# A change to a kernel

A Trainium2 kernel in raw Bass. Each change is traced through the code before it is run; then its result is given, and at the end why.

## The inputs

From the reference program:

~~~python
D_MODEL = 1024
BATCH = 1
SEQ = 1024
DEPTH = 1
N_HEADS = 8
N_KV_HEADS = 2
HEAD_DIM = 64
ATTN_WIDTH = N_HEADS * HEAD_DIM
CONV_CH = D_MODEL - ATTN_WIDTH
N_IDX_HEADS = 8
IDX_DIM = 64
TOPK_MAX = 256
CONV_K = 31
D_FF = 4 * D_MODEL
ROPE_THETA = 500000.0
Q_BLOCK = 128
EPS = 1e-6
SPLITS = (ATTN_WIDTH, N_KV_HEADS * HEAD_DIM, N_KV_HEADS * HEAD_DIM,
          N_IDX_HEADS * IDX_DIM, IDX_DIM, N_IDX_HEADS, 2 * CONV_CH)
D_IN = ATTN_WIDTH + 4 * N_KV_HEADS * HEAD_DIM // 2 + N_IDX_HEADS * IDX_DIM + IDX_DIM + N_IDX_HEADS + 2 * CONV_CH
CHUNK = 64
MIX_WIDTH = D_MODEL
POOL_WIDTH = D_MODEL // 2
POOL_GROUPS = 4
POOL_GROUP_DIM = POOL_WIDTH // POOL_GROUPS
POOL_WINDOWS = (2, 4, 8, 16)
GDN_WIDTH = MIX_WIDTH - POOL_WIDTH
GDN_HEADS = 4
GDN_HEAD_DIM = GDN_WIDTH // GDN_HEADS
CONV_WIDTH = 4
D_FF_2 = 4 * D_MODEL
IN_WIDTH = POOL_WIDTH + 4 * GDN_WIDTH + 2 * GDN_HEADS
_drawn_inputs = setup_inputs
def setup_inputs(seed=0):
    out = dict(first_inputs(seed))
    for name, value in second_inputs(seed + 1).items():
        if name != "x":
            out[name + "_2"] = value
    return out
def setup_inputs(seed=0):
    import zlib
    import numpy as np
    out = dict(_drawn_inputs(seed))
    spreads = {}
    factors = {'b_ada': 3.071,
     'g_mix': 8.0,
     'conv_b': 30.944,
     'conv_norm_g': 23.09,
     'conv_norm_b': 43.07,
     'g_mlp': 5.419,
     'norm_mix_2': 3.5,
     'gdn_norm_2': 22.654,
     'norm_mlp_2': 11.621,
     'norm_final_2': 7.854,
     'pool_scale_2': 3.428}
    for name, (base, spread) in spreads.items():
        noise = np.random.default_rng([zlib.crc32(name.encode()), seed]).standard_normal(out[name].shape)
        drawn = base * np.exp(spread * noise) if base else spread * noise
        out[name] = __import__('jax').numpy.asarray(drawn.astype(out[name].dtype))
    for name, factor in factors.items():
        out[name] = (out[name] * factor).astype(out[name].dtype)
    return out
~~~

## The kernel

This version passes the check below. Parts that the changes do not touch are left out, as marked.

~~~python
import math
from contextlib import ExitStack
import numpy as np
import concourse.bass as bass
from concourse import mybir
ACT = mybir.ActivationFunctionType
ALU = mybir.AluOpType
F32 = mybir.dt.float32
F32R = mybir.dt.float32r
BF16 = mybir.dt.bfloat16
I32 = mybir.dt.int32
I16 = mybir.dt.int16
U16 = mybir.dt.uint16
S = 1024
# ... lines 15 to 37 left out
FREQ = [1.0, 0.1939227432012558, 0.03760603070259094, 0.007292664609849453, 0.0014142135623842478,
        0.00027424818836152554, 5.3182957344688475e-05, 1.0313385246263351e-05]
N_O1 = 19
# ... lines 41 to 47 left out
class Queue:
    def __init__(self, sem):
        self.sem = sem
        self.ops = []
        self.at = 0.0
        self.ends = []
    def put(self, fn, after, us=0.1):
        self.at = max(self.at, ended(after, self)) + us
        self.ops.append((fn, after))
        self.ends.append(self.at)
        return (self, len(self.ops) - 1)
class Slot:
    def __init__(self, sem):
        self.sem = sem
        self.n = 0
        self.ends = {}
class Buffers:
    def __init__(self, n):
        self.idle = list(range(n))
        self.last = [[] for _ in range(n)]
    def take(self):
        while not self.idle:
            yield lambda: self.idle
        k = min(self.idle, key=lambda k: ended(self.last[k]))
        self.idle.remove(k)
        return k
    def give(self, k, *last):
        self.last[k] = flat(last)
        self.idle.append(k)
def ended(after, q=None):
    return max([who.ends[n] + (0.22 if who is q else 0.13) for who, n in flat(after)], default=0.0)
def together(threads, fresh):
    live = []
    def step(n):
        t = live[n]
        try:
            t[2] = next(t[0])
        except StopIteration:
            live.remove(t)
    def start(t):
        if callable(t[2]):
            return -1.0 if t[2]() else math.inf
        q, after = t[2][0:2]
        return max(q.at, ended(after, q))
    def rank(t):
        return t[1] if callable(t[2]) or len(t[2]) < 3 else t[2][2]
    threads = list(threads)
    while threads or live:
        for g, r in threads:
            live.append([g, r, None])
            step(len(live) - 1)
        threads = fresh[:]
        fresh.clear()
        if threads or not live:
            continue
        starts = [start(t) for t in live]
        first = min(starts)
        assert first < math.inf
        step(min((rank(t), s, n) for n, (t, s) in enumerate(zip(live, starts)) if s <= first + 0.2)[2])
        threads += fresh
        fresh.clear()
# ... lines 109 to 118 left out
def program(nc, A, out, dump=None):
    ctx = ExitStack()
    with ctx:
        sem = lambda name: ctx.enter_context(nc.semaphore(name))
        PE, AC, DV, PO, SP = (Queue(sem(n)) for n in ("s_pe", "s_act", "s_dve", "s_pool", "s_sp"))
        base = (nc.sbuf_base + 31) // 32 * 32
        KB = 1024
        def at(name, kb, shape, dt=F32):
            return nc.alloc_sbuf_tensor_at(name, shape, dt, offset=base + int(kb * KB))
        ps = ctx.enter_context(nc.psum_tensor("ps", [128, 4096], F32))
        def size(a):
            return math.prod(a.shape[1:])
        def small_type(a):
            return a.dtype in (BF16, I16, U16)
        def ts(q, o, i, s1, s2, op0, op1, *after, acc=None):
            n = size(o)
            us = 0.06 + n * (0.0011 if q is PO or i.name == "ps" else 0.00055)
            if acc is not None:
                return q.put(lambda e: e.tensor_scalar(o, i, s1, s2, op0, op1, accum_out=acc), flat(after), us + 0.13)
            if op1 is None:
                return q.put(lambda e: e.tensor_scalar(o, i, s1, None, op0), flat(after), us)
            return q.put(lambda e: e.tensor_scalar(o, i, s1, s2, op0, op1), flat(after), us)
        def tt(q, o, a, b, op, *after):
            us = 0.06 + size(o) * (0.165 if op == ALU.pow else 0.00225 if q is PO else 0.00105)
            return q.put(lambda e: e.tensor_tensor(o, a, b, op), flat(after), us)
        def stt(q, o, a, s, b, op0, op1, *after):
            return q.put(lambda e: e.scalar_tensor_tensor(out=o, in0=a, scalar=s, in1=b, op0=op0, op1=op1), flat(after),
                         0.06 + 0.00105 * size(o))
        def ttr(q, o, a, b, init, op0, op1, acc, *after):
            return q.put(lambda e: e.tensor_tensor_reduce(o, a, b, 1.0, init, op0, op1, acc), flat(after), 0.1 + 0.00105 * size(o))
        def cp(q, o, i, *after):
            return q.put(lambda e: e.tensor_copy(o, i), flat(after), 0.06 + 0.00105 * size(o))
        def act(o, i, f, *after, **kw):
            us = 0.2 + 0.00075 * size(o) + (0.2 if "accum_out" in kw else 0.0)
            return AC.put(lambda e: e.activation(o, i, f, **kw), flat(after), us)
        def mm(o, w, x, start, stop, *after):
            us = max(size(x), 64) * (0.00042 if x.dtype == F32R else 0.00168)
            return PE.put(lambda e: e.matmul(o, w, x, start=start, stop=stop), flat(after), us)
        def tr(o, i, idn, *after):
            return PE.put(lambda e: e.transpose(o, i, idn), flat(after), 0.11)
# ... lines 159 to 165 stand in the diff
        def memset(q, o, v, *after):
            return q.put(lambda e: e.memset(o, v), flat(after), 0.06 + 0.0003 * size(o))
        def bank(b, n=1):
            return ps[:, 512 * b:512 * (b + n)]
        vec = at("vec", 0, [128, NVEC])
# ... lines 171 to 173 left out
        WRAW, WHL, HH, Z = 5, 13, 45, 109
# ... lines 175 to 192 left out
        d_vec, d_cst, d_c, d_pos = (Slot(sem(n)) for n in ("d_vec", "d_cst", "d_c", "d_pos"))
        d_x = [Slot(sem(f"d_x{i}")) for i in range(8)]
        d_ada = [Slot(sem(f"d_ada{i}")) for i in range(4)]
        d_raw = [Slot(sem(f"d_raw{i}")) for i in range(2)]
        d_out = Slot(sem("d_out"))
        pairs = Buffers(4)
        class Weights:
            def __init__(self):
                self.n = len(STREAM)
                self.loaded = []
                self.split = []
                self.freed = {}
# ... lines 205 to 210 stand in the diff
                if N_P2 <= i < N_O2:
                    return (i - N_P2) % 2
                return (i - N_O1) % 4 if i < N_P2 else (i - N_O2) % 4
            def load(self, n):
                for i in range(len(self.loaded), min(n, self.limit)):
                    self.loaded.append(dma(raw[i % 2][:, :, :], A["w"][STREAM[i]], d_raw[i % 2],
                                           self.split[i - 2] if i >= 2 else None))
            def upto(self, n):
                for i in range(len(self.split), min(n, self.n)):
                    self.load(i + 1)
                    k = self.slot(i)
                    s, r = whl[k], raw[i % 2]
                    before = [self.held[k], self.freed[self.user[k]] if self.user[k] is not None else None]
                    self.user[k] = i
# ... lines 225 to 231 stand in the diff
            def free(self, i, tok):
                self.freed[i] = tok
        W = Weights()
        def gemm_steps(o, w, x, kts, first, last, *after):
            hi, lo, split = w
            tok = None
            todo = []
            for wk, xk in kts:
                for wp, xp in ((hi, x[0]), (hi, x[1]), (lo, x[0])):
                    for half in range(2):
                        todo.append((wp[:, wk], xp[:, xk, 512 * half:512 * (half + 1)], half))
            for n, (wp, xp, half) in enumerate(todo):
                tok = mm(o[:, 512 * half:512 * (half + 1)], wp, xp, first and n < 2, last and n >= len(todo) - 2,
                         *([split, *after] if n == 0 else []))
                yield 0.216
            return tok
        def finish(steps):
            while True:
# ... lines 250 to 345 left out
        for i in range(8):
# ... lines 347 to 360 left out
            if i < 2:
                lo = stt(DV, Hlo[:, i, :], s[:, :], mod[:, i:i + 1], Hhi[:, i, :].bitcast(F32), ALU.add, ALU.subtract, hi)
            else:
                a = ts(PO, s[:, :], s[:, :], 1.0, mod[:, i:i + 1], ALU.mult, ALU.add, hi)
                lo = tt(PO, Hlo[:, i, :], s[:, :], Hhi[:, i, :].bitcast(F32), ALU.subtract, a)
# ... lines 366 to 369 left out
        W.limit = W.n
# ... lines 371 to 375 left out
        a0 = act(ang[:, :], posi[:, :], ACT.Copy, t_pos, t_cst, scale=c("freq"))
        a1 = ts(DV, rt[0][:, :], ang[:, :], 1.0 / (2 * math.pi), MAGIC, ALU.mult, ALU.add, a0, t_dg)
        a1 = ts(DV, rt[0][:, :], rt[0][:, :], MAGIC, None, ALU.subtract, None, a1)
        for k in (C1, C2, C3):
            a1 = stt(DV, ang[:, :], rt[0][:, :], -k, ang[:, :], ALU.mult, ALU.add, a1)
        a1 = ts(DV, ang[:, :], ang[:, :], LIM, -LIM, ALU.min, ALU.max, a1)
        t_sin = act(sinT[:, :], ang[:, :], ACT.Sin, a1, scale=c("sgn"))
        a2 = act(rt[1][:, :], ang[:, :], ACT.Abs, a1)
        a2 = ts(DV, rt[1][:, :], rt[1][:, :], -1.0, math.pi / 2, ALU.mult, ALU.add, a2)
        t_cos = act(cosT[:, :], rt[1][:, :], ACT.Sin, a2)
        qi = at("qi", Z, [128, 4, 768])
        KHi, KLi = (at(n, Z + 16 + 4 * i, [128, 1024], F32R) for i, n in enumerate(("KHi", "KLi")))
        acc = [at(f"acc{i}", Z + 24 + 4 * i, [128, 1024]) for i in range(2)]
        q = at("q", Z, [128, 4, 1024])
        KH = [at(f"KH{g}", Z + 16 + 8 * g, [128, 1024], F32R) for g in range(2)]
        KL = [at(f"KL{g}", Z + 20 + 8 * g, [128, 1024], F32R) for g in range(2)]
        glu = [at(f"glu{j}", Z + 32 + j * 4.125, [128, 1056]) for j in range(4)]
        W2 = WHL + 16
        yv = [at("y0", Z + 48.5, [128, 1024])] + [at(f"y{j}", Z + 32 + (j - 1) * 4.125, [128, 1024]) for j in (1, 2)] + [at("y3", W2 + 8, [128, 1024])]
        NKEY = 128 * 33
        hik = at("hik", Z + 52.5, [128, NKEY], I16)
# ... lines 397 to 402 stand in the diff
        signs_out = [at(f"so{i}", W2 + 8 + 2 * i, [128, 1024], BF16) for i in range(2)]
        PT = [at(f"PT{i}", W2 + 2 + 2 * i, [128, 4, 128]) for i in range(3)]
        early_P = [at(f"eP{i}", HH + 48 + i, [128, 256]) for i in range(3)]
# ... lines 406 to 413 stand in the diff
        t_first = [None] * 4
        def first_product(n, kt, m):
            part, x = ((0, Hhi), (1, Hhi), (0, Hlo))[m]
            for half in range(2):
                t_first[n] = mm(bank(2 * n + half), w4[n][part][:, kt], x[:, kt, 512 * half:512 * half + 512], kt == 0 and m == 0,
# ... lines 419 to 427 left out
        for n in range(4):
            W.free(n, t_first[n])
        pairs.idle.clear()
        xfree = t_h
        hold = []
        hold.append(t_first)
        def rope(o, src, t0, src_tok, *after, rows=128):
            n = 1024 - t0
            k = yield from rots.take()
            yield DV, [src_tok, t_cos, *after]
            w = rot[k][0:rows, 0:n]
            src = src[0:rows]
            a = DV.put(lambda e: e.stream_shuffle(w, src, SWAP), flat([src_tok, rots.last[k], hold]), 0.06 + 0.00105 * n)
            b = tt(DV, o, src, cosT[0:rows, t0:1024], ALU.mult, src_tok, t_cos, *after)
            s = tt(PO, w, w, sinT[0:rows, t0:1024], ALU.mult, a, t_sin)
            yield DV, [s]
# ... lines 444 to 478 stand in the diff
            yield AC, [t]
            a_tok[j] = act(glu[j][:, 32:], bank(2 * p, 2), ACT.Copy, t, xfree)
            pairs.give(p, a_tok[j])
        def gate(j, p, t):
            k = yield from rots.take()
            yield AC, [t]
            b = act(rot[k][:, :], bank(2 * p, 2), ACT.Sigmoid, t, rots.last[k], hold)
            pairs.give(p, b)
            yield DV, [b]
            glu_tok[j] = tt(DV, glu[j][:, 32:], glu[j][:, 32:], rot[k][:, :], ALU.mult, a_tok[j], b)
            rots.give(k, glu_tok[j])
# ... lines 490 to 493 left out
        def conv_products():
            for j in range(3):
                yield lambda: j in glu_tok
                for k in range(1, 31):
                    yield lambda: len(prods) < 2
                    r = yield from rots.take()
# ... lines 500 to 507 left out
        def conv_pool():
            for j in range(3):
# ... lines 510 to 512 left out
                a = ts(PO, y[:, :], glu[j][:, 2:1026], v("conv_w", 31 * j), v("conv_b", j), ALU.mult, ALU.add, after)
                for k in range(1, 31):
# ... lines 515 to 517 left out
                    a = tt(PO, y[:, :], y[:, :], rot[r][:, :], ALU.add, a, m)
                    rots.give(r, a)
                y_tok[j] = a
        def conv_dve():
            yield lambda: 3 in glu_tok and len(signs_done) == 2
            a, y = None, yv[3]
            for k in range(31):
                yield DV, [glu_tok[3]]
                src, w = glu[3][:, 2 + k:1026 + k], v("conv_w", 93 + k)
                if k == 0:
                    a = ts(DV, y[:, :], src, w, v("conv_b", 3), ALU.mult, ALU.add, glu_tok[3], pads, hold, signs_done)
                else:
                    a = stt(DV, y[:, :], src, w, y[:, :], ALU.mult, ALU.add, a)
            y_tok[3] = a
        def key(p, t):
# ... lines 533 to 550 stand in the diff
            p = yield from pairs.take()
            yield PE, [a]
            o = bank(2 * p, 2)
# ... lines 554 to 566 stand in the diff
                n += 4
                if then is key:
                    yield lambda: "scores" in done
                p = yield from pairs.take()
                W.upto(min(n + 2, N_O1))
                t = yield from paced(gemm_steps(bank(2 * p, 2), W.get(n), (Hhi, Hlo), [(k, k) for k in range(8)], True, True, free[p]))
                W.free(n, t)
                fresh.append((then(*arg, p, t), 1))
            done["proj"] = t
# ... lines 576 to 579 left out
        t_key, t_qs = {}, {}
        def split_high(k, src, sl, *after):
            return [act(QS[k][0:64, 0:8:2, :], src[0:64, :, sl], ACT.Copy, *after, qs_free[k]),
                    act(QS[k][64:128, 1:8:2, :], src[64:128, :, sl], ACT.Copy, *after, qs_free[k])]
        def split_low(k, src, sl, hi):
            s = QS[k]
            return hi + [tt(DV, s[64:128, 0:8:2, :], src[0:64, :, sl], s[0:64, 0:8:2, :].bitcast(F32), ALU.subtract, hi[0]),
# ... lines 587 to 602 left out
        def scores():
            yield lambda: len(t_qr) == 4 and t_ws
            qr = [t_qr[n] for n in range(4)]
            yield AC, qr
            t_qs[7] = split_high(1, qi, slice(640, 768), qr, xfree, t_cos, t_sin)
            yield DV, t_qs[7]
            t_qs[7] = split_low(1, qi, slice(640, 768), t_qs[7])
            for i in (7, 6, 5, 4, 3, 2):
                n = 128 * (i + 1)
                k = i % 2
                s = yield from accs.take()
                x = acc[s]
                wait = []
                def add(h, a, p):
                    yield DV, [a]
                    if h == 0:
                        t = ts(DV, x[:, 0:n], bank(2 * p, 2)[:, 0:n], ws[:, i - 2, 0:1], 0.0, ALU.mult, ALU.add, a, t_ws, accs.last[s])
                    else:
                        t = stt(DV, x[:, 0:n], bank(2 * p, 2)[:, 0:n], ws[:, i - 2, h:h + 1], x[:, 0:n], ALU.mult, ALU.add, a, sums_of[0])
                    sums_of[0] = t
                    pairs.give(p, t)
                sums_of = [None]
                for h in range(8):
                    p = yield from pairs.take()
                    yield PE, [t_qs[i], t_ki, free[p]]
                    o = bank(2 * p, 2)
                    for c0 in range(0, n, 512):
                        c1 = min(n, c0 + 512)
                        mm(o[:, c0:c1], QS[k][:, h, :], KHi[:, c0:c1], True, False, t_qs[i], t_ki, free[p])
                        m = mm(o[:, c0:c1], QS[k][:, h, :], KLi[:, c0:c1], False, True)
                    wait.append((h, act(o[:, 0:n], o[:, 0:n], ACT.Relu, m, scale=0.125), p))
                    sl = slice(128 * (i - 3), 128 * (i - 2))
                    if h == 1 and i > 2:
                        t_qs[i - 1] = split_high((i - 1) % 2, qi, sl, qr, xfree, t_cos, t_sin)
                    if len(wait) > 1:
                        yield from add(*wait.pop(0))
                    if h == 3 and i > 2:
                        t_qs[i - 1] = split_low((i - 1) % 2, qi, sl, t_qs[i - 1])
                qs_free[k] = [m]
                yield from add(*wait.pop(0))
                fresh.append((sortable(i, s, sums_of[0]), 1))
            done["scores"] = [qs_free[0], qs_free[1]]
        SIGNS, COUNTS = ((7,), (6,)), ((2, 3), (4, 5))
# ... lines 646 to 655 left out
        def select(tiles, signs):
# ... lines 657 to 723 left out
            t_l = ts(DV, part(lack), part(need), -1.0, None, ALU.mult, None, t_need)
            for i in tiles:
                n = 128 * (i + 1)
                r = yield from rots.take()
                yield DV, rots.last[r]
                e, s = (rot[r][:, 512 * k:512 * (k + 1)].bitcast(U16)[:, 0:n] for k in range(2))
                g = rot[r][:, 512:1024].bitcast(BF16)[:, 0:n]
                a = ts(DV, e, span(hik, i), col(PA, i), None, ALU.is_equal, None, tA, keys[i], rots.last[r], hold)
# ... lines 732 to 735 left out
                a = ts(DV, g, span(hik, i), col(PA, i), NEG, ALU.is_le, ALU.mult, b)
                a = stt(DV, g, span(lok, i), col(PB, i), g, ALU.is_le, ALU.mult, a)
                t_mb[i] = stt(DV, span(mb, i), e, 0.0, g, ALU.is_equal, ALU.mult, a)
                rots.give(r, t_mb[i])
        mx, nb, sums, rec = sm(8), sm(8), sm(16), sm(8)
        units = [(i, h) for i in range(8) for h in range(8)]
        t_mix = []
# ... lines 743 to 748 stand in the diff
            pt_bank = [free[Tp], free[Tp]]
            st, sf = {}, {}
# ... lines 751 to 757 stand in the diff
                i, h = units[u]
                n = 128 * (i + 1)
                p = yield from pairs.take()
                yield PE, [t_qs[i], t_k[h // 4], free[p]]
                o = bank(2 * p, 2)
                for c0 in range(0, n, 512):
                    c1 = min(n, c0 + 512)
                    mm(o[:, c0:c1], QS[i % 2][:, h, :], KH[h // 4][:, c0:c1], True, False, t_qs[i], t_k[h // 4], free[p])
                    t = mm(o[:, c0:c1], QS[i % 2][:, h, :], KL[h // 4][:, c0:c1], False, True)
# ... lines 767 to 769 left out
            def peak(u):
                i, h = units[u]
                n = 128 * (i + 1)
                P, Sm = (early_P, early_S) if i < 2 else (late_P, late_S)
# ... lines 774 to 777 left out
                m = c("causal")[:, 256 - n:256] if i < 2 else mb[:, koff[i]:koff[i] + n]
                s, pb = Sm[u % 2][:, 0:n], P[u % len(P)][:, 0:n]
                a = ttr(DV, s, bank(2 * p, 2)[:, 0:n], m, NEG, ALU.add, ALU.max, mx[:, h:h + 1],
                        t, t_cst if i < 2 else t_mb[i], sf.get(("Sm", u % 2, i < 2)), t_h_read)
# ... lines 782 to 788 stand in the diff
                st[u, "exp"] = e
            def turn(u, j0):
                i, h = units[u]
                P = early_P if i < 2 else late_P
                pb = P[u % len(P)]
# ... lines 794 to 798 left out
                for j in range(j0, j1):
                    t = tr(o[:, 128 * (j - j0):128 * (j - j0 + 1)], pb[:, 128 * j:128 * (j + 1)], ident, st[u, "exp"], pt_bank[g % 2])
                a = act(PT[g % 3][:, 0:j1 - j0, :], o[:, 0:128 * (j1 - j0)].rearrange("p (j c) -> p j c", c=128),
                        ACT.Copy, t, pt_free[g % 3], hold)
                pt_bank[g % 2] = [a]
                st[u, "pt", j0] = g, a
                sf["P", u % len(P), i < 2] = t
            def pv(u, j0):
# ... lines 807 to 810 left out
                rows = slice(64 * (h % 2), 64 * (h % 2) + 64)
# ... lines 812 to 822 left out
            def outputs(i, t):
# ... lines 824 to 827 left out
                a = DV.put(lambda e: e.reciprocal(rec, sums[:, k:k + 8]), [st[8 * i + h, "exp"] for h in range(8)])
                sf["rec", i % 2] = a
                wide, bc = rot[r][:, 0:512], rot[r][:, 512:1024]
                a = cp(DV, wide.rearrange("p (h d) -> p h d", d=64), rec.unsqueeze(2).to_broadcast([128, 8, 64]), a, rots.last[r], hold)
                p = yield from pairs.take()
# ... lines 833 to 836 left out
                yield AC, [m]
                a = act(bc, b, ACT.Copy, m, rots.last[r])
                pairs.give(p, a)
                yield DV, [a, t]
                a = tt(DV, o, o, bc, ALU.mult, a, t)
                rots.give(r, a)
                sl = slice(128 * i, 128 * i + 128)
                ov = o.rearrange("p (j c) -> p j c", c=128)
                yield AC, [a]
                hi = act(Hhi[:, 0:4, sl], ov, ACT.Copy, a, t_h_read)
                yield DV, [hi]
# ... lines 848 to 854 stand in the diff
            yield from qk(0)
            yield from peak(0)
            yield from qk(1)
            for u in range(64):
                i, h = units[u]
                if u + 1 < 64:
                    yield from peak(u + 1)
# ... lines 862 to 868 stand in the diff
                    low(i + 1)
                for j0 in (0, 4):
                    if j0 <= i:
                        yield from turn(u, j0)
# ... lines 873 to 876 left out
            done["att"] = [st[63, "qk"][1], st[63, "exp"], t_mix[-1], t_qs[7], pt_free, pt_bank, o_free, sf["Sm", 0, False], sf["Sm", 1, False],
                           [t_mb[i] for i in t_mb]]
            pairs.give(Op, o_free)
            pairs.give(Tp, pt_bank)
# ... lines 881 to 884 left out
        def conv_norm():
            yield lambda: "proj" in done and len(y_tok) == 4
            t_h_read = done["proj"]
# ... lines 888 to 898 left out
            for j in range(4):
                yield DV, [b]
                t.append(stt(DV, yv[j][:, :], o, -1.0 / 512, yv[j][:, :], ALU.mult, ALU.add, b, y_tok[j]))
                s = act(lsq[(j + 1) % 2][:, :] if j else lsum[:, :], yv[j][:, :], ACT.Square, t[j], t_h_read, t_cv.get(j - 2), b)
                if j:
                    yield DV, [s]
                    s = tt(DV, lsum[:, :], lsum[:, :], lsq[(j + 1) % 2][:, :], ALU.add, s, t_cv.get(j - 1))
# ... lines 906 to 913 left out
                t[j] = tt(DV, yv[j][:, :], yv[j][:, :], o, ALU.mult, a)
            pairs.give(p, t)
            for j in range(4):
                yield AC, [t[j]]
# ... lines 918 to 924 stand in the diff
        for j in range(4):
            lo = tt(PO if j % 2 else DV, Hlo[:, 4 + j, :], yv[j][:, :], Hhi[:, 4 + j, :].bitcast(F32), ALU.subtract, t_cv["hi", j], t_att)
            t_mix.append([t_cv["hi", j], lo])
        conv_all = [y_tok[j] for j in range(4)]
        W.held[2] = [pt for pt in (t_att, jnk_free)]
        W.held[3] = [conv_all, t_mix, t_att]
        W.upto(N_O1 + 2)
        XT = at("XT", Z, [128, 8, 1024])
        t_xt = [dma(XT[:, i, :], A["x"][i], d_x[i], t_att if i >= 4 else t_qs[7]) for i in range(8)]
        ada = [at(f"adb{i}", Z + kb, [128, 1024]) for i, kb in enumerate((60.75, 64.75, 81, 85))]
        cs2 = at("cs2", Z + 93, [128, 1024])
        a = dma(cs2[:, :], A["c"].to_broadcast([128, 1024]), d_c, t_att, conv_all)
# ... lines 937 to 940 left out
        def modulations():
            loaded = 0
            for n, j in enumerate(mods):
                while loaded < min(32, n + (3 if n < 21 else 2)):
# ... lines 945 to 951 left out
        def square_sums(acc_, sq, *after):
            last = {0: [], 1: []}
# ... lines 954 to 971 left out
        def output(n0, t_in, ready, drain, halves):
            for hf in range(2):
                sl = slice(512 * hf, 512 * hf + 512)
                for i in range(8):
# ... lines 976 to 978 left out
                    hi, lo, split = W.get(n)
# ... lines 980 to 998 left out
        def norm1(hf):
# ... lines 1000 to 1003 left out
            for i in range(8):
# ... lines 1005 to 1012 left out
                if PO.at < DV.at:
                    a = ts(PO, s[:, :], s[:, :], 1.0, mod[:, 24 + i:25 + i], ALU.mult, ALU.add, hi)
                    lo = tt(PO, Hlo[:, i, sl], s[:, :], Hhi[:, i, sl].bitcast(F32), ALU.subtract, a)
                else:
                    yield DV, [hi]
                    lo = stt(DV, Hlo[:, i, sl], s[:, :], mod[:, 24 + i:25 + i], Hhi[:, i, sl].bitcast(F32), ALU.add, ALU.subtract, hi, t_half[hf])
# ... lines 1019 to 1025 left out
        def mlp(n0, t_in, start, t_res, scale, drain, cap, by_half):
# ... lines 1027 to 1036 left out
            def up(f, p, hf):
                n = chunk["up", f // 2] + f % 2
                hi, lo, split = W.get(n)
# ... lines 1040 to 1049 left out
            def hidden(f, p, t):
# ... lines 1051 to 1065 left out
                if DV.at < PO.at - 1.0:
                    yield DV, [hi]
                    lo = tt(DV, Ulo[u][:, :], r[:, :], Uhi[u][:, :].bitcast(F32), ALU.subtract, hi)
                else:
                    lo = tt(PO, Ulo[u][:, :], r[:, :], Uhi[u][:, :].bitcast(F32), ALU.subtract, hi)
                r_free[f] = lo
                u_tok[f] = [hi, lo]
            def down(g):
# ... lines 1074 to 1077 left out
                for sl in HALVES if g == 15 and by_half else (slice(0, 1024),):
                    for d in range(8):
# ... lines 1080 to 1083 left out
                        for j in range(2):
                            hi, lo, split = ws_[j]
# ... lines 1086 to 1121 left out
        def main1():
            yield from output(N_O1, t_in1, lambda i: 16 + i in t_mod, drain1, t_half)
# ... lines 1124 to 1138 left out
        d_sp = [Slot(sem(f"d_sp{i}")) for i in range(8)]
        t_in2, t_spill, sq_tok, t_gg = [], [], [], []
        def next_rows(d, a):
            if not t_gg:
                old = [t_x1[0, 1], t_h2[1][7], t_mod[47]]
# ... lines 1144 to 1146 left out
            lo = stt(DV, Hlo[:, d, :], XT[:, d, :], gg[:, d:d + 1], Hhi[:, d, :].bitcast(F32), ALU.mult, ALU.subtract, hi)
# ... lines 1148 to 1161 left out
        (_, KN), (_, KTp), (_, QT), (_, VN), (QD2, QD) = (
            heads4(n, 8 * i) for i, n in enumerate(("KN", "KTp", "QT", "VN", "QD")))
# ... lines 1164 to 1179 left out
        d_cst2, d_wpool = Slot(sem("d_cst2")), Slot(sem("d_wpool"))
# ... lines 1181 to 1204 left out
        def inv_norm(h, src, sq, scale, bias, *after):
            r = rn[rn_n[0] % 4]
            old = rn_free[rn_n[0] % 4]
# ... lines 1208 to 1218 left out
        def prep_natural(kind, h):
            def go():
                src, dst = (KTp[h], KN[h]) if kind == "k" else (QT[h], QD[h])
                o, old, s = job_banks()
# ... lines 1223 to 1231 left out
        def prep_turn(kind, h):
            def go():
                src, dst = (KN[h], KTp[h]) if kind == "k" else (QD[h], QT[h])
                o, old, s = job_banks()
# ... lines 1236 to 1242 left out
        def prep_decayed(h):
            def go():
                o, old, s = job_banks()
# ... lines 1246 to 1250 left out
        def prep_value(h):
            def go():
                o, old, s = job_banks()
# ... lines 1254 to 1259 left out
        def gates():
            o, old, s = job_banks()
# ... lines 1262 to 1285 left out
        def cumulate():
            o, old, s = job_banks()
# ... lines 1288 to 1301 left out
        SILUZ = [at(f"siluz{j}", Z + 4 * j, [128, 1024]) for j in range(4)]
# ... lines 1303 to 1305 left out
        def pool(g):
# ... lines 1307 to 1311 left out
            for s in range(g + 1):
                dst = padd[s % 2]
# ... lines 1314 to 1323 left out
            def product():
                o, old, s = job_banks()
# ... lines 1326 to 1334 left out
        def norms2():
            o, old, s = job_banks()
# ... lines 1337 to 1398 left out
        def delta(p):
            heads = (2 * p, 2 * p + 1)
            pend = []
            def rest_of(it, h, g, gc, t_d, t_qk):
                DT = scr[0] if it % 2 == 0 else scr[2]
# ... lines 1404 to 1416 left out
            for h in heads:
                for g in range(2):
                    DT = scr[0] if it % 2 == 0 else scr[2]
# ... lines 1420 to 1463 left out
            for g in range(2):
                sl = slice(4 * g, 4 * g + 4)
                S_ = []
                for i, h in enumerate(heads):
                    La, Lb, Qf = sets[i]
                    N = KTp[h][:, sl, :]
                    old = [lt[i], tok["DT", 0], tok["DT", 1], tok["gmt"]] if i == 0 else [lt[i], r, q]
# ... lines 1471 to 1518 left out
            t_v, t_S, t_o, t_read = [bf[4]], [bf[5]], [bf[6]], {}
# ... lines 1520 to 1583 left out
        def gate_out(h):
            o, old, s = job_banks()
# ... lines 1586 to 1589 left out
            lo = tt(PO, Hlo[:, 4 + h, :], SILUZ[h][:, :], Hhi[:, 4 + h, :].bitcast(F32), ALU.subtract, hi)
# ... lines 1591 to 1609 left out
        for g in range(4):
            hi = act(Hhi[:, g, :], pout[g][:, :], ACT.Copy, tok["pout", g], tok["gemm"])
            lo = tt(PO, Hlo[:, g, :], pout[g][:, :], Hhi[:, g, :].bitcast(F32), ALU.subtract, hi)
# ... lines 1613 to 1615 left out
        d_xt = [Slot(sem(f"d_xt{i}")) for i in range(8)]
        rbc = at("rbc", Z + 84, [128, 1024])
        o, old, s = job_banks()
# ... lines 1619 to 1627 left out
        W.held[2] = W.held[3] = [pair_end[1], tok["scr"], tok["gemm"], [tok["pout", g] for g in range(4)], tok["xread"]]
# ... lines 1629 to 1641 left out
        def split4(hf):
            sl = HALVES[hf]
            for i in range(8):
# ... lines 1645 to 1648 left out
                lo = stt(DV, Hlo[:, i, sl], XT[:, i, sl], v("norm_mlp_2", i), Hhi[:, i, sl].bitcast(F32), ALU.mult, ALU.subtract, hi)
# ... lines 1650 to 1692 left out
        for dst, ap in tail:
            last = [(q, len(q.ops) - 1) for q in (PE, AC, DV, PO) if q.ops]
            dma(dst, ap, d_out, last)
        needed = {}
        for q in queues:
            for _, after in q.ops:
                for who, n in after:
                    if isinstance(who, Queue):
                        needed.setdefault(who.sem.name, set()).add(n)
        rank = {k: {n: r + 1 for r, n in enumerate(sorted(s))} for k, s in needed.items()}
        def emit(q, e):
            seen = {}
            mine = rank.get(q.sem.name, {})
            for n, (fn, after) in enumerate(q.ops):
                for who, m in after:
                    val = rank[who.sem.name][m] if isinstance(who, Queue) else m
                    if seen.get(who.sem.name, 0) < val:
                        e.wait_ge(who.sem, val)
                        seen[who.sem.name] = val
                ins = fn(e)
                if n in mine:
                    ins.then_inc(q.sem, 1)
        with nc.Block() as block:
            @block.sync
            def _(e):
                emit(SP, e)
                e.wait_ge(d_out.sem, d_out.n)
            @block.tensor
            def _(e):
                emit(PE, e)
            @block.scalar
            def _(e):
                emit(AC, e)
            @block.vector
            def _(e):
                emit(DV, e)
            @block.gpsimd
            def _(e):
                emit(PO, e)
def constants():
    k = np.zeros((128, NCST), np.float32)
    def put(name, a):
        at, n = CST[name]
        k[:, at:at + n] = a
# ... lines 1737 to 1745 stand in the diff
    put("after", i > j)
    put("future", np.where(j < i, NEG, 0.0))
    put("m64", (i // 64 == j // 64) & (i % 64 < 32) & (j % 64 >= 32))
    put("m128", (i < 64) & (j >= 64))
    put("block", i // 32 == j // 32)
    put("strict", j[:, 0:32] > i % 32)
    put("eye", j[:, 0:32] == i % 32)
    put("count", 1.0 / (1.0 + j[:, 0:16]) + 0.0 * i)
    return k
def layout(inp):
    g = {n: np.asarray(a) for n, a in inp.items()}
    f = np.float32
    def cols(a):
        return np.ascontiguousarray(a.reshape(-1, 128).T)
    parts = []
    for name in VEC:
        a = g[name]
        a = a[0] if a.ndim > 1 else a
        if name in ("conv_w", "conv_w_2"):
            taps, ch = a.shape
            parts.append(a.T.reshape(ch // 128, 128, taps).transpose(1, 0, 2).reshape(128, -1))
        elif name in ("a_log_2", "dt_bias_2"):
            parts.append(np.broadcast_to(a[None, :], (128, 4)))
        else:
            parts.append(cols(a))
    vec = np.ascontiguousarray(np.concatenate(parts, 1))
    def up(w):
        k, n = w.shape
# ... lines 1774 to 1780 stand in the diff
    def mlp(wu, wd):
        u, d = up(wu), wd.reshape(32, 128, 8, 128)
        out = []
        for k in range(17):
            if k < 16:
# ... lines 1786 to 1788 left out
        return np.concatenate(out, 0)
    w2 = g["w_in_2"][0]
    cols2 = {"p": 0, "q": 512, "k": 1024, "v": 1536, "z": 2048}
    w2 = [np.concatenate([w2[:, 2560:2568], np.zeros((1024, 120), f)], 1) if n == "ab" else
          w2[:, cols2[n[0]] + 128 * int(n[1]):cols2[n[0]] + 128 * int(n[1]) + 128] for n in ORDER2]
    chunks = [up(w1), up(g["w_out"][0]), mlp(g["w_up"][0], g["w_down"][0]), up(np.concatenate(w2, 1)),
              up(g["w_out_2"][0]), mlp(g["w_up_2"][0], g["w_down_2"][0])]
    w = np.ascontiguousarray(np.concatenate(chunks, 0))
    return {
        "x": np.ascontiguousarray(g["x"][0].T).reshape(8, 128, 1024),
        "c": np.ascontiguousarray(g["c"]).reshape(1, 1024),
        "pos": np.ascontiguousarray(g["positions"]).reshape(1, 1024),
# ... lines 1801 to 1818 left out
~~~

## The check

Each version is built for the chip and then run in the instruction-level simulator with its race detector on. The run must end, and the outputs must be finite and agree with the reference within bounds. A version can fail by a data race, a semaphore race, a deadlock, NaN or inf, wrong values, a read of memory that it has not written, or a refusal by the build. The simulator fills memory that was never written with NaN and refuses most reads of bytes that still belong to an earlier tile. The race detector takes semaphore waits and drains, with what follows from them, as order. Queue order serves between TensorE's matmuls and transposes, except in the row-tile case below; on another engine it does not order a compute instruction's write after an earlier compute instruction's read, whatever the distance. It also counts as data races, when nothing orders them, two engines on one PSUM bank and 32-partition quadrant, reads included; two matmuls from different row tiles of one tiling mode into one bank and quadrant; and two Pool instructions in which different Q7 cores both read or both write the same 16 partitions, the cores being counted from each operand's start partition. A wait on an engine's compute instruction covers its earlier compute instructions. Most reads of SBUF or PSUM bytes last written under another tensor's name are refused, padding included.

## Change 1, to the kernel above

~~~diff
--- before.py
+++ after.py
@@ -159,7 +159,7 @@
         def dma(o, i, slot, *after):
             slot.n += 16
             t = SP.put(lambda e: e.dma_start(o, i).then_inc(slot.sem, 16), flat(after), 0.45)
-            bus[0] = max(bus[0], SP.ends[t[1]]) + 128 * size(o) * 4 / 3.5e5
+            bus[0] = max(bus[0], SP.ends[t[1]]) + math.prod(o.shape) * 4 / 3.5e5
             slot.ends[slot.n] = bus[0] + 2.0
             return (slot, slot.n)
         bus = [0.0]
@@ -205,6 +205,7 @@
                 self.held = [None] * 4
                 self.user = [None] * 4
                 self.limit = 4
+                self.eager = True
             def slot(self, i):
                 if i < N_O1:
                     return i if i < 4 else (i - 4) % 2
@@ -225,7 +226,17 @@
                     hi = act(s[:, 0], r[:, :, :], ACT.Copy, self.loaded[i], before)
                     lo = tt(PO, s[:, 1], r[:, :, :], s[:, 0].bitcast(F32), ALU.subtract, hi)
                     self.split.append([hi, lo])
-                    self.load(i + 2)
+                    if self.eager:
+                        self.load(i + 2)
+            def loader(self, n):
+                self.eager = False
+                while len(self.loaded) < min(n, self.n):
+                    i = len(self.loaded)
+                    yield lambda: i - 2 < len(self.split) or i < len(self.loaded)
+                    if i == len(self.loaded):
+                        yield SP, self.split[i - 2]
+                        self.load(i + 1)
+                self.eager = True
             def get(self, i):
                 s = whl[self.slot(i)]
                 return s[:, 0], s[:, 1], self.split[i]
@@ -397,6 +408,7 @@
         mb = at("mb", Z + 52.5, [128, NKEY], BF16)
         lok = at("lok", Z + 60.75, [128, NKEY], U16)
         V = at("V", Z + 69, [128, 8, 128])
+        park = at("park", Z + 69, [128, 1024])
         QS = [at(f"QS{i}", Z + 73 + 4 * i, [128, 8, 128], F32R) for i in range(2)]
         rot = [at("rot0", Z + 89, [128, 1024]), at("rot1", Z + 93, [128, 1024]), at("rot2", W2 + 12, [128, 1024])]
         jnk = [at("jnk0", Z + 97, [128, 896], U16), at("jnk1", W2, [128, 1024], U16)]
@@ -406,8 +418,10 @@
         early_S = [at(f"eS{i}", HH + 52 + i, [128, 256]) for i in range(2)]
         late_P = [at(f"P{i}", Z + 81 + 4 * i, [128, 1024]) for i in range(2)]
         late_S = [at(f"Sm{i}", HH + 54 + 4 * i, [128, 1024]) for i in range(2)]
-        SWAP = [(p + 8) % 16 if p < 16 else p for p in range(32)]
+        SWAP = [(p + 8) % 16 + p // 16 * 16 for p in range(32)]
         rots, accs = Buffers(3), Buffers(2)
+        d_rot = [Slot(sem(f"d_rot{i}")) for i in range(3)]
+        d_ki, d_park, d_k = Slot(sem("d_ki")), Slot(sem("d_park")), Slot(sem("d_k"))
         rots.last[0] = rots.last[1] = [t_cos, t_sin]
         fresh = []
         w4 = [W.get(n) for n in range(4)]
@@ -444,35 +458,57 @@
             r = tt(DV, o, o, w, ALU.add, s, b)
             rots.give(k, r)
             return r, b
-        t_qr, t_ki, t_ws, glu_tok, t_k, t_v, t_q, done = {}, [], [], {}, [], [], [], {}
+        t_qr, t_ki, t_ws, t_park, glu_tok, t_k, t_v, t_q, done = {}, [], [], [], {}, [], [], {}, {}
+        def queries(n, dst, tokens, p, t, *after):
+            w = dst.shape[2]
+            k = yield from rots.take()
+            src, o = bank(2 * p, 2)[:, 1024 - w:1024], rot[k][:, 0:w]
+            if n == 0:
+                a, rd = yield from rope(o, src, 1024 - w, t, rots.last[k], hold)
+            else:
+                yield AC, [t, rots.last[k]]
+                a = rd = act(o, src, ACT.Copy, t, rots.last[k], hold)
+            pairs.give(p, rd)
+            yield SP, [a]
+            for h in range(8):
+                r = 64 * (h % 2) + 16 * n
+                a = dma(dst[r:r + 16, h // 2, :], o[16 * h:16 * h + 16, :], d_rot[k], a, after)
+            rots.give(k, a)
+            tokens[n] = a
         def query_turn(n, p, t):
-            t_qr[n], rd = yield from rope(qi[:, n, :], bank(2 * p, 2)[:, 256:1024], 256, t, xfree)
-            pairs.give(p, rd)
+            yield from queries(n, qi, t_qr, p, t, xfree)
         wif, kr = acc
         small_1 = small_at[0]
         ws = sm(48).rearrange("p (i h) -> p i h", h=8)
         def index_keys(p, t):
+            k = yield from rots.take()
             yield AC, [t]
             t_wif = act(wif[:, :], bank(2 * p, 2), ACT.Copy, t, xfree)
             pairs.give(p, t_wif)
-            r, rd = yield from rope(kr[0:64, :], wif[:, :], 0, t_wif, xfree, rows=64)
-            hi0 = act(KHi[0:64, :], kr[0:64, :], ACT.Copy, r, xfree)
-            hi1 = act(KHi[64:128, :], kr[0:64, :], ACT.Copy, r, xfree)
-            yield DV, [hi0]
-            lo0 = tt(DV, KLi[0:64, :], kr[0:64, :], KHi[0:64, :].bitcast(F32), ALU.subtract, hi0, xfree)
-            lo1 = tt(DV, KLi[64:128, :], kr[0:64, :], KHi[0:64, :].bitcast(F32), ALU.subtract, hi0, xfree)
-            t_ki.extend([hi0, hi1, lo0, lo1])
+            r, _ = yield from rope(kr[0:64, :], wif[:, :], 0, t_wif, xfree, rows=64)
+            kf = rot[k]
+            yield SP, [r]
+            for b in (0, 64):
+                dma(kf[b:b + 16, :], kr[0:16, :], d_ki, r, rots.last[k], hold)
+                a = dma(kf[b + 16:b + 64, :], wif[64:112, :], d_ki, t_wif)
+            t_park.append(dma(park[0:32, :], kr[16:48, :], d_park, r, xfree))
+            yield AC, [a]
+            hi = act(KHi[:, :], kf[:, :], ACT.Copy, a, xfree)
+            yield DV, [hi]
+            lo = tt(DV, KLi[:, :], kf[:, :], KHi[:, :].bitcast(F32), ALU.subtract, hi)
+            rots.give(k, lo)
+            t_ki.extend([hi, lo])
             p = yield from pairs.take()
             yield PE, [t_wif]
             for i in range(2, 8):
                 a = tr(bank(2 * p, 2)[:, 128 * (i - 2):128 * (i - 1)], wif[:, 128 * i:128 * (i + 1)], ident, t_wif, free[p])
             yield DV, [a]
-            t_ws.append(ts(DV, ws, bank(2 * p, 2)[:, 0:768].rearrange("p (i c) -> p i c", c=128)[:, :, 64:72],
+            t_ws.append(ts(DV, ws, bank(2 * p, 2)[:, 0:768].rearrange("p (i c) -> p i c", c=128)[:, :, 48:56],
                            8 ** -0.5, None, ALU.mult, None, a))
             pairs.give(p, t_ws[0])
             accs.idle.clear()
             for k in range(2):
-                accs.give(k, t_ws, t_ki)
+                accs.give(k, t_ws, t_ki, t_park)
         pads = [memset(PO, glu[j][:, 0:32], 0.0, xfree) for j in range(4)]
         a_tok = {}
         def gate_input(j, p, t):
@@ -533,18 +569,22 @@
             yield lambda: "scores" in done and len(t_key) == 6
             kf = q[:, 3, :]
             old = [done["scores"], [t_key[i] for i in t_key]]
-            r, rd = yield from rope(kf, bank(2 * p, 2), 0, t, old)
-            pairs.give(p, rd)
+            yield AC, [t]
+            a = act(kf, bank(2 * p, 2), ACT.Copy, t, old)
+            pairs.give(p, a)
+            yield SP, [a]
             for g in range(2):
-                mine, other = slice(64 * g, 64 * g + 64), slice(64 - 64 * g, 128 - 64 * g)
-                a = act(KH[g][mine, :], kf[mine, :], ACT.Copy, r, old)
-                b = act(KH[g][other, :], kf[mine, :], ACT.Copy, r, old)
+                for b in (0, 64):
+                    dma(q[b:b + 16, g, :], park[16 * g:16 * g + 16, :], d_k, t_park, old)
+                    d = dma(q[b + 16:b + 64, g, :], kf[64 * g:64 * g + 48, :], d_k, a)
+            t_park.append(d)
+            for g in range(2):
+                yield AC, [d]
+                a = act(KH[g][:, :], q[:, g, :], ACT.Copy, d, old)
                 yield DV, [a]
-                d = tt(DV, KL[g][mine, :], kf[mine, :], KH[g][mine, :].bitcast(F32), ALU.subtract, a, old)
-                e = tt(DV, KL[g][other, :], kf[mine, :], KH[g][mine, :].bitcast(F32), ALU.subtract, a, old)
-                t_k.append([a, b, d, e])
+                t_k.append([a, tt(DV, KL[g][:, :], q[:, g, :], KH[g][:, :].bitcast(F32), ALU.subtract, a, old)])
         def value(p, t):
-            yield lambda: "scores" in done and len(t_key) == 6
+            yield lambda: "scores" in done and len(t_key) == 6 and len(t_park) == 2
             yield AC, [t]
             a = act(q[:, 2, :], bank(2 * p, 2), ACT.Copy, t, done["scores"], [t_key[i] for i in t_key])
             pairs.give(p, a)
@@ -554,13 +594,11 @@
             for b in range(8):
                 t = tr(o[:, 128 * b:128 * (b + 1)], q[:, 2, 128 * b:128 * (b + 1)], ident, a, free[p])
             yield AC, [t]
-            t_v.append(act(V[:, :, :], o.rearrange("p (b c) -> p b c", c=128), ACT.Copy, t, xfree))
+            t_v.append(act(V[:, :, :], o.rearrange("p (b c) -> p b c", c=128), ACT.Copy, t, t_park))
             pairs.give(p, t_v[0])
         def query(n, p, t):
             yield lambda: len(t_k) == 2 and t_v
-            r, rd = yield from rope(q[:, n, :], bank(2 * p, 2), 0, t, t_k, t_v)
-            pairs.give(p, rd)
-            t_q.append(r)
+            yield from queries(n, q, t_q, p, t, t_k, t_v)
         def projections():
             todo = ([query_turn, 3], *([f, j] for j in range(4) for f in (gate_input, gate)), [key], [value], *([query, n] for n in range(4)))
             for n, (then, *arg) in enumerate(todo):
@@ -743,6 +781,7 @@
         def attention():
             yield lambda: "proj" in done and len(t_q) == 4
             t_h_read = done["proj"]
+            all_q = [t_q[n] for n in range(4)]
             Op = yield from pairs.take()
             Tp = yield from pairs.take()
             o_free = [free[Op], free[Op]]
@@ -751,7 +790,7 @@
             pt_n = [0]
             pt_free = [None] * 3
             def high(i):
-                t_qs[i] = split_high(i % 2, q, slice(128 * i, 128 * i + 128), t_q)
+                t_qs[i] = split_high(i % 2, q, slice(128 * i, 128 * i + 128), all_q)
             def low(i):
                 t_qs[i] = split_low(i % 2, q, slice(128 * i, 128 * i + 128), t_qs[i])
             def qk(u):
@@ -782,7 +821,7 @@
                 pairs.give(p, a)
                 b = ts(DV, nb[:, h:h + 1], mx[:, h:h + 1], -0.125, None, ALU.mult, None, a, sf.get(("nb", h)))
                 k = 8 * (i % 2) + h
-                e = act(pb, s, ACT.Exp, b, sf.get(("P", u % len(P), i < 2)), t_h_read, t_q, t_cos, t_sin, sf.get(("rec", i % 2)),
+                e = act(pb, s, ACT.Exp, b, sf.get(("P", u % len(P), i < 2)), t_h_read, all_q, t_cos, t_sin, sf.get(("rec", i % 2)),
                         scale=0.125, bias=nb[:, h:h + 1], accum_out=sums[:, k:k + 1])
                 sf["Sm", u % 2, i < 2] = e
                 sf["nb", h] = e
@@ -848,7 +887,7 @@
                 lo = tt(DV, Hlo[:, 0:4, sl], ov, Hhi[:, 0:4, sl].bitcast(F32), ALU.subtract, hi, t_h_read)
                 o_free[i % 2] = [lo]
                 t_mix.append([hi, lo])
-            yield AC, [t_q]
+            yield AC, all_q
             high(0)
             yield DV, [t_qs[0]]
             low(0)
@@ -862,7 +901,7 @@
                 if u + 2 < 64:
                     yield from qk(u + 2)
                 if h == 1 and i < 7:
-                    yield AC, [t_q]
+                    yield AC, all_q
                     high(i + 1)
                 if h == 3 and i < 7:
                     yield DV, [t_qs[i + 1]]
@@ -918,7 +957,7 @@
                 t[j] = act(yv[j][:, :], yv[j][:, :], ACT.Silu, t[j], scale=v("conv_norm_g", j), bias=v("conv_norm_b", j))
                 hi = act(Hhi[:, 4 + j, :], yv[j][:, :], ACT.Copy, t[j], t_cv[3], a)
                 t_cv["hi", j] = hi
-        together([(index_keys(0, t_first[0]), 1)] + [(query_turn(n, n + 1, t_first[n + 1]), 1) for n in range(3)] + [(projections(), 2), (scores(), 0), *((select(tiles, True), 0) for tiles in SIGNS),
+        together([(W.loader(N_O1 + 2), 0), (index_keys(0, t_first[0]), 1)] + [(query_turn(n, n + 1, t_first[n + 1]), 1) for n in range(3)] + [(projections(), 2), (scores(), 0), *((select(tiles, True), 0) for tiles in SIGNS),
                  (select(COUNTS[0], False), 2), (select(COUNTS[1], False), 3), (attention(), 2), (conv_products(), 1), (conv_pool(), 4), (conv_dve(), 5), (conv_norm(), 2)], fresh)
         t_att = done["att"]
         t_proj = done["proj"]
@@ -1737,9 +1776,8 @@
     p = np.arange(128)
     put("ident", np.eye(128))
     put("causal", np.concatenate([np.zeros((128, 128)), np.where(p[None, :] <= p[:, None], 0.0, NEG)], 1))
-    r = p % 64
-    put("freq", np.where(r < 16, np.array(FREQ, np.float32)[r % 8], 0.0)[:, None])
-    put("sgn", np.where(r < 8, -1.0, 1.0)[:, None])
+    put("freq", np.array(FREQ, np.float32)[p % 8][:, None])
+    put("sgn", np.where(p % 16 < 8, -1.0, 1.0)[:, None])
     i, j = p[:, None], p[None, :]
     put("upto", i <= j)
     put("mid", (i <= j) * 1.0 - (i <= 63))
@@ -1774,7 +1812,12 @@
         return w.reshape(8, 128, n // 128, 128).transpose(2, 1, 0, 3)
     w1 = g["w_in"][0]
     qc, kc, vc, qic = w1[:, 0:512], w1[:, 512:640], w1[:, 640:768], w1[:, 768:1280]
-    kiw = np.concatenate([w1[:, 1280:1352], np.zeros((1024, 56), f)], 1)
+    z = lambda n: np.zeros((1024, n), f)
+    kic = w1[:, 1280:1344]
+    kiw = np.concatenate([kic[:, 0:16], kc[:, 0:16], kc[:, 64:80], w1[:, 1344:1352], z(8), kic[:, 16:64], z(16)], 1)
+    kc = np.concatenate([kc[:, 16:64], z(16), kc[:, 80:128], z(16)], 1)
+    by_features = lambda w: w.reshape(1024, 8, 4, 16).transpose(0, 2, 1, 3).reshape(1024, 512)
+    qc, qic = by_features(qc), by_features(qic)
     cu = w1[:, 1352:2376]
     cu = np.concatenate([cu[:, 128 * j + o:128 * j + o + 128] for j in range(4) for o in (0, 512)], 1)
     w1 = np.concatenate([kiw, qic, cu, kc, vc, qc], 1)
~~~

### Trace

1. Hunks, in order.
 - `dma`: the bus cost model now uses `math.prod(o.shape)`.
 - `Weights`: an `eager` flag and a `loader` generator; touches raw[0..1] and d_raw.
 - `park` at Z+69 (4 KiB), the bytes of V.
 - SWAP now also permutes rows 16..31 of a quadrant; new semaphores d_rot×3, d_ki, d_park, d_k.
 - `queries`: evacuates PSUM into rot, then eight DMAs into qi or q.
 - `index_keys`: kf in a rot buffer, four d_ki DMAs, one d_park DMA; ws columns 48:56.
 - `key`: copy to q[:,3], eight d_k DMAs, full-height KH/KL. `value` gates on t_park. `query` uses `queries`.
 - `t_q` becomes a dict, with `all_q` in attention; loader joins `together`.
 - freq/sgn repeat per 16 rows; weight columns are reordered.

2. Do the columns match the rows? kiw is 16+16+16+8+8+48+16 = 128. Rows 0:16 hold the index key's rotary part, 16:32 and 32:48 the two K heads' rotary parts, 48:56 the index weights, 64:112 the rest of the index key. `kf[b:b+16]` takes kr[0:16] and `kf[b+16:b+64]` takes wif[64:112], so kf holds the 64 features twice, as KHi did. ws reads 48:56 from the unrotated wif. `park[0:32]` takes kr[16:48]; `park[16*g:16*g+16]` is head g. kc places features 16:64 of head g at 64g..64g+47, which is what `kf[64 * g:64 * g + 48]` reads. Consistent.

3. Queries. `by_features` gives tile n features 16n..16n+15 of heads 0..7, so `o[16 * h:16 * h + 16]` is head h. It lands at `r = 64 * (h % 2) + 16 * n`, column h//2: n=0,h=0 → row 0, column 0; n=1,h=3 → row 80, column 1; n=3,h=7 → rows 112..127, column 3. `split_high` reads even heads from rows 0:64 and odd heads from 64:128. Only n=0 is rotated, and frequencies `p % 8` with sign by `p % 16 < 8` suit 16-row groups. SWAP for p=16 gives 24, for p=31 gives 23. The values hold.

4. d_rot: can one wait be met by other increments? Each DMA's waits include `a`, the previous DMA, so values climb 16, 32, … 128 one at a time. The next use of that buffer's semaphore follows an act waiting `rots.last[k]` or, for n=0, rope's Vector multiply waiting it, and intermediate owners printed here wait it as well. The Trainium skill's DMA page says two DMAs sharing a semaphore make partial waits unsafe; on d_ki and d_k only the full totals are waited on: four DMAs → 64, eight → 128. Nothing partial is trusted.

5. kf buffer in index_keys. The first DMA waits r, `rots.last[k]` and `hold`; the second waits only t_wif. SP executes waits in order before issuing, so the second issues after the first one's waits. hi waits d_ki ≥ 64; lo waits hi and reads KHi and kf. Dropped xfree on lo: hi waits xfree itself, so lo inherits it. kr and wif are acc[1] and acc[0]: `accs.give(k, t_ws, t_ki, t_park)` covers the transposes, the d_ki reads (through hi) and the park read.

6. park against V. Park is written after r and xfree. In `key`, DMAs read it after t_park and `scores`. `value` needs `len(t_park) == 2`, so its V write waits d_park 16 and d_k 128, when every park read has ended. V's lost xfree follows through d_park. Each name's bytes are written under that name before their reads: park rows 0:32 only are read.

7. q region in `key`. `kf` is q[:,3], Z+12..16; q[:,0] and q[:,1] overlay qi. The act and the park DMAs wait `old` (scores and t_key); the kf DMAs wait a, behind them on SP. Could a DMA write q[:,g] while QS splits still read qi? done["scores"] are PE matmuls that waited on the splits. KH act waits d at 128; KL waits that act. `queries` into q waits t_k and t_v: t_k covers q[:,0:2] readers and, through d, q[:,3]; t_v covers the transposes of q[:,2]. Closed by `t_k, t_v`.

8. Nested tuple: `dma(..., d_rot[k], a, after)` passes `after` unstarred, (xfree,) or (t_k, t_v). Whether `flat` recurses into a tuple that is not a token lies in lines 109 to 118, left out; no failure can be charged on that.

9. Rot buffers: three, while index_keys and n=0 queries each need two. The first trip: index_keys takes one and yields AC; query_turn 0 takes one and, inside rope with no yield between, the third. query_turn 1 and 2 wait empty-handed. Query 0's rope gives one back, so index_keys or a one-buffer query takes it and finishes. Later only query(0) holds one while asking for another; gate, printed select code and the convolution release without asking for query's buffer. conv_products is capped by `len(prods) < 2`, released by conv_pool. No cycle in the host scheduling; every wait names an earlier put, so the emitted queues cannot cycle either.

10. Loader. After start i ≥ 4, given `limit` 4 filled earlier. Middle trip i=10: needs split[8], then loads raw[0] waiting it. If `upto` loads first, `i == len(self.loaded)` is false and it skips. Last trip i=20 needs split[18], produced by `W.upto(19)`. It then ends and restores eager. `upto(21)` finds both loaded and then loads 21 with split[19]. raw[0] is refilled earlier than before; other users of raw, if any, are not printed.

11. PSUM: pairs are given after the sole reader; in rope b follows the shuffle on Vector, and its completion covers it. rot2 overlays weight slot 3; `hold` contains t_first, so the copies wait. cosT and sinT, read only by rope, are covered by all_q[0] before Exp overwrites; the d_rot DMA waited r, which waited the Pool multiply.

12. Legality: DMAs are SBUF to SBUF, fp32 both sides, partitions in dim 0; none touch PSUM. The removed half-height subtractions took two inputs in one quadrant anyway, and the new ones do too. Six more semaphores stay below the 256 on the core, of which some are reserved, on the printed ones.

13. Weighing: no certain fault and no possible race found. The riskiest access is the V write over park, closed by `ACT.Copy, t, t_park` with `len(t_park) == 2`. The remaining doubt is unseen helper code, which would show as a build refusal. The forecast is a pass.

Verdict before the run: it passes the check (chance of passing: 77 in 100).

### Result

The version passed the check.

## Why change 1 passed

A near version failed with a data race:

~~~text
PsumBankConflict: PSUM bank conflict (core 0): DVE READ(ps) and the earlier Activation READ(ps) both use PSUM bank 0, partitions 0-31, and nothing orders them: the earlier instruction is Activation instruction #27 and engine DVE is only synchronized with Activation instructions through #26.
Prior Instruction I-13122 : ACT Activation wait:S[s_pool]>=18 out=[dt.float32@acc0_82_set:[[1024, 128], [1, 1024]]] in=[dt.float32@ps_set:[[4096, 128], [1, 1024]], 0, 1, 0] func=ActivationFunctionType.Copy  update:S[s_act]++1
[cut]
~~~

From that version to this one:

~~~diff
--- before.py
+++ after.py
@@ -206,4 +206,5 @@
                 self.user = [None] * 4
                 self.limit = 4
+                self.eager = True
             def slot(self, i):
                 if i < N_O1:
@@ -226,5 +227,15 @@
                     lo = tt(PO, s[:, 1], r[:, :, :], s[:, 0].bitcast(F32), ALU.subtract, hi)
                     self.split.append([hi, lo])
-                    self.load(i + 2)
+                    if self.eager:
+                        self.load(i + 2)
+            def loader(self, n):
+                self.eager = False
+                while len(self.loaded) < min(n, self.n):
+                    i = len(self.loaded)
+                    yield lambda: i - 2 < len(self.split) or i < len(self.loaded)
+                    if i == len(self.loaded):
+                        yield SP, self.split[i - 2]
+                        self.load(i + 1)
+                self.eager = True
             def get(self, i):
                 s = whl[self.slot(i)]
@@ -474,6 +485,6 @@
             yield AC, [t]
             t_wif = act(wif[:, :], bank(2 * p, 2), ACT.Copy, t, xfree)
-            r, rd = yield from rope(kr[0:64, :], bank(2 * p, 2), 0, t, xfree, rows=64)
-            pairs.give(p, t_wif, rd)
+            pairs.give(p, t_wif)
+            r, _ = yield from rope(kr[0:64, :], wif[:, :], 0, t_wif, xfree, rows=64)
             kf = rot[k]
             yield SP, [r]
@@ -947,5 +958,5 @@
                 hi = act(Hhi[:, 4 + j, :], yv[j][:, :], ACT.Copy, t[j], t_cv[3], a)
                 t_cv["hi", j] = hi
-        together([(index_keys(0, t_first[0]), 1)] + [(query_turn(n, n + 1, t_first[n + 1]), 1) for n in range(3)] + [(projections(), 2), (scores(), 0), *((select(tiles, True), 0) for tiles in SIGNS),
+        together([(W.loader(N_O1 + 2), 0), (index_keys(0, t_first[0]), 1)] + [(query_turn(n, n + 1, t_first[n + 1]), 1) for n in range(3)] + [(projections(), 2), (scores(), 0), *((select(tiles, True), 0) for tiles in SIGNS),
                  (select(COUNTS[0], False), 2), (select(COUNTS[1], False), 3), (attention(), 2), (conv_products(), 1), (conv_pool(), 4), (conv_dve(), 5), (conv_norm(), 2)], fresh)
         t_att = done["att"]
~~~

The place that could break most easily is the start of `index_keys`, where the first pair's PSUM is evacuated. In the near version `rope` took `bank(2 * p, 2)` as its source, so Vector's shuffle and multiply read the same banks that `act(wif[:, :], bank(2 * p, 2), ACT.Copy, t, xfree)` was reading on Activation. `rope` was given `t`, not `t_wif`, so no wait ordered the two readers.

The message shows this: an Activation Copy from `ps` into `acc0`, the buffer of `wif`, is instruction #27, and Vector was synchronized only through #26. Vector's instruction is not named; likely it is the rope's shuffle.

The rule is stated in the check and in the Trainium skill's PSUM page: two engines on one bank and quadrant at once collide, reads against reads included.

In this version `rope(kr[0:64, :], wif[:, :], 0, t_wif, xfree, rows=64)` reads SBUF, and its Vector instructions wait on `t_wif`. Activation's copy is then the pair's only reader, which is why `pairs.give(p, t_wif)` suffices. The kernel before the change had this same form.

The loader hunks change when weight loads are issued; the message does not concern them.

On a chip. No chip run of this version is shown, and a pass in the simulator leaves that open.

The trace in hindsight. The forecast was right. Step 11 touched the deciding place: "pairs are given after the sole reader". It did not quote `wif[:, :], 0, t_wif`, the line that makes Activation the sole reader in `index_keys`, and step 13 named the park write as riskiest instead.

That phrase is loose for query 0: rope has two Vector reads of the bank, the shuffle and the multiply; `b` covers both, as the step's next clause says. Step 9 is too strong in "only query(0) holds one while asking for another": `yield lambda: len(prods) < 2` lets `conv_products` reach `r = yield from rots.take()` with one product still outstanding, whose buffer `conv_pool` gives back.

Steps 4 and 9 rested partly on left-out users of rot, and step 10 left open whether left-out code uses raw. The pass settles step 8's doubt about nested tuples for the build and simulator.

To carry over. When a change moves or adds a read of a PSUM bank, list every engine that reads that bank and find the wait between each two, reads against reads included; copying once to SBUF and waiting on that copy removes the pair.
